# A change to a kernel

A Trainium2 kernel in raw Bass. Each change is traced through the code before it is run; then its result is given, and at the end why.

## The inputs

From the reference program:

~~~python
D_MODEL = 2048
BATCH = 1
SEQ = 256
DEPTH = 1
N_META = 16
RWKV_HEAD = 64
RWKV_HEADS = D_MODEL // RWKV_HEAD
RWKV_DIM = RWKV_HEADS * RWKV_HEAD
DECAY_LORA = 96
ICL_LORA = 96
GATE_LORA = 256
DECAY_SCALE = math.exp(-0.5)
GN_EPS = 64e-5
POOL_WINDOWS = (2, 4, 8, 16)
POOL_GROUPS = len(POOL_WINDOWS)
POOL_DIM = D_MODEL // 2
POOL_GROUP_DIM = POOL_DIM // POOL_GROUPS
N_BRANCHES = 2
RWKV_SPLITS = (RWKV_DIM, RWKV_DIM, RWKV_DIM, DECAY_LORA, ICL_LORA, GATE_LORA)
RWKV_COLS = sum(RWKV_SPLITS)
IN_COLS = RWKV_COLS + POOL_DIM + N_BRANCHES * D_MODEL
PEER_HEADS = 8
PEER_TOPK = 16
N_KEYS = 128
N_EXPERTS = N_KEYS * N_KEYS
PEER_KEY_DIM = 256
PEER_HALF = PEER_KEY_DIM // 2
PEER_BLOCK = 128
DN_ALPHA = (2.0 * DEPTH) ** 0.25
DN_BETA = (8.0 * DEPTH) ** -0.25
LN_EPS = 1e-5
kernel_name = 'hybrid_rwkv7_pool_peer_deepnorm'
_drawn_inputs = setup_inputs
def setup_inputs(seed: int = 0) -> dict:
    key = jax.random.key(seed)
    ks = iter(jax.random.split(key, 40))
    nrm = lambda shape, scale: jax.random.normal(next(ks), shape, jnp.float32) * scale
    uni = lambda shape, lo, hi: jax.random.uniform(next(ks), shape, jnp.float32, lo, hi)
    L, D = DEPTH, D_MODEL
    return {
        'x': nrm((BATCH, SEQ, D), 1.0),
        'meta_tokens': nrm((N_META, D), 1.0),
        'ln_in_g': 1.0 + nrm((D,), 0.05),
        'ln_in_b': nrm((D,), 0.05),
        'w_in': nrm((L, D, IN_COLS), D ** -0.5),
        'mu_shift': uni((L, RWKV_COLS), 0.0, 1.0),
        'w0': uni((L, RWKV_DIM), -4.0, 2.0),
        'w_w2': nrm((L, DECAY_LORA, RWKV_DIM), DECAY_LORA ** -0.5),
        'a0': nrm((L, RWKV_DIM), 0.5),
        'w_a2': nrm((L, ICL_LORA, RWKV_DIM), ICL_LORA ** -0.5),
        'w_g2': nrm((L, GATE_LORA, RWKV_DIM), GATE_LORA ** -0.5),
        'k_k': 0.85 + nrm((L, RWKV_DIM), 0.05),
        'k_a': 1.0 + nrm((L, RWKV_DIM), 0.05),
        'r_k': nrm((L, RWKV_HEADS, RWKV_HEAD), 0.1),
        'gn_g': 1.0 + nrm((L, RWKV_DIM), 0.05),
        'gn_b': nrm((L, RWKV_DIM), 0.05),
        'w_pool': nrm((L, POOL_GROUPS, POOL_GROUP_DIM, POOL_GROUP_DIM), POOL_GROUP_DIM ** -0.5),
        'pool_scale': 1.0 + nrm((L, POOL_DIM), 0.1),
        'b_gate': nrm((L, N_BRANCHES, D), 0.1),
        'w_branch_a': nrm((L, RWKV_DIM, D), RWKV_DIM ** -0.5),
        'w_branch_b': nrm((L, POOL_DIM, D), POOL_DIM ** -0.5),
        'w_out': nrm((L, D, D), DN_BETA * D ** -0.5),
        'ln1_g': 1.0 + nrm((L, D), 0.05),
        'ln1_b': nrm((L, D), 0.05),
        'w_q_peer': nrm((L, D, PEER_HEADS * PEER_KEY_DIM), D ** -0.5),
        'sub_keys': nrm((L, 2, N_KEYS, PEER_HALF), PEER_HALF ** -0.5),
        'u_table': nrm((L, N_EXPERTS, D), D ** -0.5),
        'v_table': nrm((L, N_EXPERTS, D), DN_BETA),
        'ln2_g': 1.0 + nrm((L, D), 0.05),
        'ln2_b': nrm((L, D), 0.05),
    }
def setup_inputs(seed=0):
    import zlib
    import numpy as np
    out = dict(_drawn_inputs(seed))
    spreads = {}
    factors = {}
    for name, (base, spread) in spreads.items():
        noise = np.random.default_rng([zlib.crc32(name.encode()), seed]).standard_normal(out[name].shape)
        drawn = base * np.exp(spread * noise) if base else spread * noise
        out[name] = __import__('jax').numpy.asarray(drawn.astype(out[name].dtype))
    for name, factor in factors.items():
        out[name] = (out[name] * factor).astype(out[name].dtype)
    return out
~~~

## The kernel

This version passes the check below. Parts that the changes do not touch are left out, as marked.

~~~python
import concourse.bass as bass
from concourse import mybir
from contextlib import ExitStack
import numpy as np
F32 = mybir.dt.float32
I32 = mybir.dt.int32
U32 = mybir.dt.uint32
F32R = mybir.dt.float32r
ALU = mybir.AluOpType
ACT = mybir.ActivationFunctionType
AX = mybir.AxisListType
P = 128
D = 2048
KT = D // P
META = 16
SEQ = 256
T = META + SEQ
TT = SEQ // P
HEAD = 64
PAIRS = D // P
CH = 64
NCH = 5
TP = NCH * CH
PAD = TP - T
DECAY_LORA = ICL_LORA = 96
GATE_LORA = 256
DECAY = float(np.exp(-0.5))
# ... lines 28 to 47 left out
HALF = CH // 2
ROW_ALIGN = 512
def constants():
    both = np.zeros((P, NKEPT + NCONST), np.float32)
    kept, c = both[:, :NKEPT], both[:, NKEPT:]
    p, s = np.arange(P)[:, None], np.arange(P)[:, None] % CH
    kept[:, C_ID:C_ID + P] = np.eye(P)
    c[:, C_ONES:C_ONES + P] = p // HEAD == np.arange(P)[None] // HEAD
    c[:, C_SCAN:C_SCAN + TP] = np.arange(TP)[None] % CH != 0
    t = np.arange(CH)[None]
    c[:, C_SU:C_SU + CH] = s < t
    c[:, C_IU:C_IU + CH] = s <= t
    u, q = np.arange(HALF)[None], np.arange(P)[:, None] % HALF
    c[:, C_M1:C_M1 + HALF] = (q % 2 == 0) & (u == q + 1)
    c[:, C_M1 + HALF:C_M1 + CH] = u == q
    c[:, C_IST:C_IST + CH] = s == t
    c[:, C_LEV:C_LEV + CH] = (s // HALF == t // HALF) & (s < t)
    for i in range(1, LEVELS):
        b = 1 << i
        c[:, C_LEV + CH * i:C_LEV + CH * (i + 1)] = (s // b % 2 == 1) & (t // b == s // b - 1)
    c[:, C_CEN:C_CEN + CH] = (s == t) - 1.0 / HEAD
# ... lines 69 to 71 left out
(V_MUR, V_MUK, V_MUV, V_W0, V_A0, V_KK, V_KA, V_RK, V_GNG, V_GNB, V_BG0, V_BG1,
 V_OMR, V_OMK, V_OMV, V_W0H, V_A0H, V_KAH, V_KAC) = range(19)
NRAW, NVEC = 12, 19
class Core:
# ... lines 76 to 91 left out
    def ps(self, name, shape, ctx):
        return ctx.enter_context(self.nc.psum_tensor(name, shape, F32))
    def open_weights(self, w, ctx):
# ... lines 95 to 99 left out
        self.halves = [(W, h, i * D + b * P) for b in range(PAIRS) for i in range(3) for h in range(2)]
# ... lines 101 to 105 left out
    def open_routing(self):
# ... lines 107 to 109 left out
        self.rs = self.over("norm_rs", [P, TT, 4], small + 224)
# ... lines 111 to 123 left out
        self.ef, self.ex = self.over("expert_sides", [P, 2, TOPK], small + 640), self.over("expert_f", [P, TOPK], small + 768)
# ... lines 125 to 164 left out
    def round_half(self, act, g):
        wait(act, self.s_used, g - 2)
        act.wait_ge(self.s_raw[g % 3], 16 * (g // 3) + 16)
        self.nc.scalar.copy(self.w_high[g % 3][:].bitcast(F32R), self.w_raw[g % 3][:]).then_inc(self.s_rounded, 1)
# ... lines 169 to 171 left out
def wait(eng, sem, value):
    if not isinstance(value, int) or value > 0:
        eng.wait_ge(sem, value)
# ... lines 175 to 178 left out
def split(nc, high, low, x):
# ... lines 180 to 185 left out
        mm = nc.tensor.matmul(out, a.bitcast(F32R), b.bitcast(F32R), start=start and n == 0, stop=stop and n == 2)
    return mm
def front_stage(k, w):
    nc = k.nc
    with ExitStack() as ctx:
# ... lines 191 to 195 left out
        stats, mv, rs = sb("ln_stats", [P, 3, 4, 6]), sb("ln_mean_var", [P, 3, 2]), sb("ln_rstd", [P, 3, 2])
# ... lines 197 to 205 left out
        pp = [k.ps(f"lora_project{i}", [P, T], ctx) for i in range(4)]
        s_meta, s_x = k.sem("in_meta"), [k.sem("in_x0"), k.sem("in_x1")]
        s_id, s_gb_raw, s_gb_turn, s_gb = k.sem("in_identity"), k.sem("in_ln_rows"), k.sem("in_ln_turned"), k.sem("in_ln_vectors")
        s_const, s_zero, s_raw, s_pv, s_om = (k.sem(f"in_{n}") for n in ("const", "zero", "raw", "vectors_turned", "one_minus_mu"))
# ... lines 210 to 237 left out
        def _(pool):
# ... lines 239 to 248 left out
            for r in rows:
                done = 0
                while done < r.shape[0]:
                    n = min(r.shape[0] - done, P - at % P)
                    pool.dma_start(raw[at % P:at % P + n, at // P, :], r[done:done + n, :]).then_inc(s_raw, 16)
                    done, at = done + n, at + n
# ... lines 255 to 258 left out
        def _(pe):
# ... lines 260 to 317 left out
            for kt in range(KT):
# ... lines 319 to 321 left out
                mm = product(nc, k.project[0][:, 0:T], (k.w_high[g][:, kh, :], k.w_rest[g][:, kh, :]),
# ... lines 323 to 326 left out
        def _(act):
# ... lines 328 to 336 left out
            def round_lora(g, own=slice(0, POOL0 - LORA0)):
                act.wait_ge(s_w[g], 16)
                return nc.scalar.copy(lhigh[:, QK * g:QK * g + QK, own].bitcast(F32R), lraw[:, QK * g:QK * g + QK, own])
# ... lines 340 to 342 left out
            nc.scalar.activation(scrap, k.h[:, 0, :], ACT.Copy, accum_out=total).then_inc(s_sum, 1)
            act.wait_ge(s_sum, 1)
            nc.scalar.activation(minus_mean, total, ACT.Copy, scale=-1.0 / D).then_inc(s_sum, 1)
            root(0)
            act.wait_ge(s_sum, 2)
            nc.scalar.activation(scrap, k.h[:, 0, :], ACT.Square, bias=minus_mean, accum_out=squares).then_inc(s_squares, 1)
# ... lines 349 to 351 left out
            nc.scalar.activation(shift, minus_mean, ACT.Copy, scale=rs[:, 1, 1:2]).then_inc(s_first_root, 1)
            act.wait_ge(s_first_root, 2)
            for q in range(4):
                x = k.h[:, 0, 512 * q:512 * q + 512]
                nc.scalar.activation(x, x, ACT.Identity, scale=rs[:, 1, 1:2], bias=shift).then_inc(s_first, 1)
                if q == 1:
                    act.wait_ge(s_gb_turn, 1)
                    nc.scalar.copy(gb[:], pv[:, 256:256 + 2 * KT]).then_inc(s_gb, 1)
            root(1)
            act.wait_ge(s_gb, 1)
            for n, (t, q) in enumerate(PIECES):
# ... lines 363 to 371 left out
                for j in range(4):
                    kt = 4 * q + j
                    ins = nc.scalar.activation(turned[t][:, kt, :], tp[(n + 1) % 3][:, j * P:(j + 1) * P], ACT.Identity,
                                               scale=gb[:, kt:kt + 1], bias=gb[:, KT + kt:KT + kt + 1])
# ... lines 376 to 379 left out
            def own(n):
# ... lines 381 to 383 left out
                nc.scalar.activation(k.lora[0:c, i, :], pp[i][0:c, :], ACT.Copy, scale=k.om_lora[0:c, i:i + 1]).then_inc(s_own, 1)
# ... lines 385 to 398 left out
        def _(dve):
# ... lines 400 to 463 left out
            v.tensor_copy(k.vec[:, 0:8, :], pv[:, 0:P].rearrange("p (v r) -> p v r", r=16))
            v.tensor_copy(k.vec[:, 8:NRAW, :], pv[:, P:P + 64].rearrange("p (v r) -> p v r", r=16))
# ... lines 466 to 468 left out
            v.tensor_scalar(k.vec[:, V_OMR:V_OMV + 1, :], k.vec[:, V_MUR:V_MUV + 1, :], -1.0, 1.0, ALU.mult, ALU.add)
            v.tensor_scalar(k.vec[:, V_W0H:V_A0H + 1, :], k.vec[:, V_W0:V_A0 + 1, :], 0.5, None, ALU.mult)
            v.tensor_scalar(k.vec[:, V_KAH, :], k.vec[:, V_KA, :], 0.5, None, ALU.mult)
            v.tensor_scalar(k.vec[:, V_KAC, :], k.vec[:, V_KA, :], -0.5, 1.0, ALU.mult, ALU.add)
            for g in range(3):
                k.rest_half(dve, g)
            def mix(n):
# ... lines 476 to 478 left out
                v.scalar_tensor_tensor(out=k.lora[0:c, i, 1:T], in0=pp[i][0:c, 0:T - 1], scalar=k.mu_lora[0:c, i:i + 1],
                                       in1=k.lora[0:c, i, 1:T], op0=ALU.mult, op1=ALU.add).then_inc(s_mix, 1)
            def residual(g, op, t):
                v.tensor_tensor(k.h[:, t, :], k.h[:, t, :], g, op)
            dve.wait_ge(s_wide, 32)
            dve.wait_ge(s_turn, 1 + 4 * TT)
            residual(gam, ALU.mult, 0)
            mix(0)
            residual(gam, ALU.mult, 1)
            mix(1)
            d()
            residual(bet, ALU.add, 0)
            mix(2)
# ... lines 492 to 516 stand in the diff
CARRIED = (1, 2, 3)
STREAM = ("split", "f", "e")
def schedule(order, units):
    for b in range(-1, PAIRS + 5):
        for name, i, stage in order:
            p = b - stage
            if 0 <= p < (PAIRS + 5 if name in STREAM else PAIRS):
                units[name](i, p, p % 2)
def pool_window(nc, a, scratch, length):
    n, d = nc.vector, nc.vector.drain
    x, size, c0, at = a, 1, 0, 0
    d()
    while size < length:
        y = scratch[at]
        n.tensor_tensor(y[:, c0 + size:T], x[:, c0 + size:T], x[:, c0:T - size], ALU.add)
        d()
        x, c0, size, at = y, c0 + size, 2 * size, 1 - at
    return n.scalar_tensor_tensor(out=a[:, META:], in0=x[:, META:T], scalar=1.0 / length, in1=a[:, META:], op0=ALU.mult, op1=ALU.subtract)
def rwkv_stage(k, w):
    nc = k.nc
    with ExitStack() as ctx:
# ... lines 538 to 544 left out
        sg, am, cs, csm = sb("decay_sigmoid", [P, TP]), sb("rate", [P, TP]), sb("decay_sum", [P, TP]), sb("decay_sum_prev", [P, TP])
        pe_, pi, pm = sb("decay_prod", [P, TP]), sb("decay_prod_inv", [P, TP]), sb("decay_prod_prev", [P, TP])
        kn, sq, rn = sb("k_for_norm", [P, TP]), sb("k_square", [P, TP]), sb("k_rnorm", [P, TP])
        k2, t1, rk = sb("k_mixed", [P, TP]), sb("k_scale", [P, TP]), sb("r_k_prod", [P, TP])
        gate, bon = three("gate", [P, SEQ]), three("bonus", [P, SEQ])
        ast, rst = two("A_st", [P, NCH, CH]), three("R_st", [P, NCH, CH])
        bst, kst, vst = (sb(n, [P, NCH, CH]) for n in ("B_st", "K_st", "V_st"))
        ends = two("chunk_decay", [P, NCH])
        ltd, lto, zs = (sb(n, [P, NCH, CH]) for n in ("LT_diag", "LT_off", "Z_st"))
        xs, yz = sb("X_blocks", [P, NCH, HALF]), sb("Y_LX_blocks", [P, 2, NCH, HALF])
        yb, lx = yz[:, 0], yz[:, 1]
        mt, ys = two("MT_st", [P, NCH, CH]), two("Y_st", [P, NCH, CH])
        rbk, tok = two("RBKT_st", [P, 8, CH]), two("BKV_by_token", [P, 3 * NCH - 2, CH])
        rhs, u, spc, s = sb("rhs", [P, CH]), sb("U", [P, CH]), sb("S_decayed", [P, CH]), two("S", [P, CH])
        yc, ysq, rstd = sb("y", [P, SEQ]), sb("y_square", [P, SEQ]), sb("y_rstd", [P, SEQ])
        pr = k.project
        low = k.ps("low_rank", [P, 512], ctx)
        inv = [k.ps(f"invert{i}", [P, 512], ctx) for i in range(3)]
        ch = [k.ps(f"chain{i}", [P, 512], ctx) for i in range(2)]
        c3 = lambda t, n=CH: t.rearrange("p (c t) -> p c t", t=n)
        names = ("lora_w", "own", "shifted", "lora_mm", "sig", "csum", "exps",
# ... lines 566 to 573 stand in the diff
        turn, center = k.const[:, C_IST:C_IST + CH], k.const[:, C_CEN:C_CEN + CH]
        upper, lower = k.const[:, C_BLK:C_BLK + 1], k.const[:, C_BLK + 1:C_BLK + 2]
        heads = (slice(0, HEAD), slice(HEAD, P))
        real = slice(PAD, TP)
        flat = lambda t: t[:].rearrange("p c t -> p (c t)")[:, real]
        rhs_ps, u_ps, var_ps = ch[0][:, 0:CH], ch[0][:, CH:2 * CH], ch[0][:, 256:512]
        s_ps, y_ps = inv[0][:, TP:TP + CH], ch[1][:, P:P + SEQ]
        def mask(c0, n):
            return k.const[:, c0:c0 + CH].rearrange("p (c t) -> p c t", c=1).to_broadcast((P, n, CH))
        def block_mask(c0, n):
            return k.const[:, c0:c0 + HALF].rearrange("p (c t) -> p c t", c=1).to_broadcast((P, n, HALF))
        def by_head(out, wts, x, start=True, stop=True):
            for h in heads:
                mm = nc.tensor.matmul(out[h], wts[h], x[h], start=start, stop=stop)
            return mm
        def by_token(par, n, c):
            return tok[par][:, n * (NCH - 1) + c, :]
        def chunks(i):
            return range(1 if (1 << i) >= META else 0, NCH)
# ... lines 593 to 595 left out
        def _(sp):
            for b in range(PAIRS):
# ... lines 598 to 603 left out
            for g in range(PAIRS * 6, k.merge_at + GATES + 3):
                k.load_half(sp, g)
        @block.gpsimd
        def _(pool):
            for t in (*ast, bst, kst, vst):
                nc.gpsimd.memset(t[:, 0, 0:PAD], 0.0).then_inc(q["zero"], 1)
            nc.gpsimd.memset(eps[:], GN_EPS).then_inc(q["zero"], 1)
        @block.tensor
        def _(pe):
            at, lead = [KT], [KT]
            def f(n, b, par):
                for _ in range(n):
# ... lines 616 to 627 left out
                    mm = product(nc, pr[tile % 2][:, 0:T - t0], (k.w_high[g % 3][:, kh, :], k.w_rest[g % 3][:, kh, :]),
                                 (k.hT_high[:, kt, t0:T], k.hT[:, kt, t0:T]), kt == 0, kt == KT - 1)
# ... lines 630 to 632 left out
            def lw(_, p, par):
# ... lines 634 to 636 left out
                nc.tensor.matmul(low[:, 0:T], ww2[:], k.lora[0:DECAY_LORA, 0, :], start=True, stop=True).then_inc(q["lora_mm"], 1)
            def la(_, p, par):
                wait(pe, q["sig"], p * 3 + 1)
                nc.tensor.matmul(low[:, 0:T], wa2[:], k.lora[0:ICL_LORA, 1, :], start=True, stop=True).then_inc(q["lora_mm"], 1)
            def lg(_, p, par):
                wait(pe, q["sig"], p * 3 + 2)
                for j in range(2):
                    mm = nc.tensor.matmul(low[:, 0:SEQ], wg2[:, j, :], k.lora[:, 2 + j, META:T], start=(j == 0), stop=(j == 1))
                mm.then_inc(q["lora_mm"], 1)
            def nm(_, p, par):
                wait(pe, q["sig"], p * 3 + 3)
                wait(pe, q["ksq"], p + 1)
                nc.tensor.matmul(low[:, 0:T], ones, sq[:, real], start=True, stop=True).then_inc(q["norm"], 1)
            def bo(_, p, par):
# ... lines 651 to 665 stand in the diff
                for n, lhs in enumerate((bst, kst)):
                    for c in range(1, NCH):
                        m = n * (NCH - 1) + c - 1
                        mm = by_head(inv[1][:, m * CH:(m + 1) * CH], lhs[:, c, :], rst[p % 3][:, c, :])
                mm.then_inc(q["gram2"], 1)
            order = [(n, c) for n in range(3) for c in range(NCH if n == 2 else NCH - 1)]
            def t(j, p, par):
                if j:
                    wait(pe, q["tok"], p * 2 + j)
                else:
                    wait(pe, q["st"], p + 1)
                    wait(pe, q["vst"], p + 1)
                for m, (n, c) in enumerate(order[8 * j:8 * j + 8]):
                    mm = by_head(low[:, m * CH:(m + 1) * CH], (bst, kst, vst)[n][:, c, :], center if n == 2 else turn)
                mm.then_inc(q["tok_mm"], 1)
            def Z(i, p, par):
# ... lines 682 to 687 left out
                if i == LEVELS - 1:
                    wait(pe, q["off"], p + 1)
                for c in chunks(i):
                    mm = by_head(inv[2][:, c * HALF:(c + 1) * HALF], (lto if i == LEVELS - 1 else ltd)[:, c, :], xs[:, c, :])
                mm.then_inc(q["Z"], 1)
            def T_(i, p, par):
                wait(pe, q["Zst"], p * 5 + i)
                wait(pe, q["Y"], p * LEVELS + i)
                if i == 1:
                    wait(pe, q["rbr"], p + 1)
                for c in chunks(i):
                    if i in CARRIED:
                        mm = by_head(inv[1][:, c * CH:(c + 1) * CH], zs[:, c, :], yz[:, :, c, :])
                    else:
                        mm = by_head(inv[1][:, c * HALF:(c + 1) * HALF], zs[:, c, :], yb[:, c, :])
                mm.then_inc(q["WT"], 1)
# ... lines 704 to 709 stand in the diff
                    output(c - 1, p, par)
                if c:
                    wait(pe, q["S"], p * 4 + c)
                    mm = by_head(rhs_ps, ast[par][:, c, :], s[c % 2], start=False)
                mm.then_inc(q["rhs"], 1)
            def output(c, p, par):
                if c == 1:
                    wait(pe, q["Yc"], p)
                y = y_ps[:, (c - 1) * CH:c * CH]
                by_head(y, s[c % 2], rst[p % 3][:, c, :], stop=False)
                by_head(y, by_token(par, 2, c), rbk[par][:, NCH - 2 + c, :], start=False, stop=False)
                by_head(y, u, rbk[par][:, c - 1, :], start=False).then_inc(q["Yo"], 1)
            def u_(c, p, par):
                wait(pe, q["rhsc"], p * 5 + c + 1)
                wait(pe, q["Y"], p * LEVELS + LEVELS)
                by_head(u_ps, ys[par][:, c, :], rhs).then_inc(q["U"], 1)
            def s_(c, p, par):
                wait(pe, q["Uc"], p * 5 + c + 1)
                if c < NCH - 1:
                    if c == 0:
                        wait(pe, q["off"], min(p + 2, PAIRS))
                    by_head(s_ps, by_token(par, 1, c), by_token(par, 2, c), stop=False)
                    by_head(s_ps, by_token(par, 0, c), u, start=False).then_inc(q["Snew"], 1)
                else:
# ... lines 734 to 739 stand in the diff
            f(3 * KT, PAIRS + 5, 0)
        @block.scalar
        def _(act):
            def sp_(u, b, par):
                if 3 <= b * 6 + u < k.merge_at + 2:
                    k.round_half(act, b * 6 + u)
            def e(i, p, par):
                if p >= PAIRS:
                    return
                o = (V_OMR, V_OMK, V_OMV)[i]
                t = (r, kx, v)[i][par]
                if i == 0:
                    wait(act, q["st"], p - 1)
                    wait(act, q["rst"], p - 1)
                wait(act, k.s_used, p * 6 + 2 * i + 2)
                nc.scalar.activation(t[:, real], pr[(3 * p + i) % 2][:, 0:T], ACT.Copy, scale=k.vec[:, o, p:p + 1]).then_inc(q["own"], 1)
            def kn_(_, p, par):
                wait(act, q["shifted"], p * 3 + 3)
                wait(act, q["st"], p)
                nc.scalar.activation(kn[:, real], kx[par][:, real], ACT.Copy, scale=k.vec[:, V_KK, p:p + 1])
            def sq_(_, p, par):
# ... lines 761 to 774 stand in the diff
                nc.scalar.activation(sg[:, real], low[:, 0:T], ACT.Tanh, scale=0.5, bias=k.vec[:, V_W0H, p:p + 1]).then_inc(q["sig"], 1)
                wait(act, q["sig"], p * 3 + 1)
                nc.scalar.activation(sg[:, real], sg[:, real], ACT.Copy, scale=0.5, bias=0.5).then_inc(q["sg"], 1)
            def la(_, p, par):
                wait(act, q["st"], p)
                wait(act, q["lora_mm"], p * 3 + 2)
                nc.scalar.activation(am[:, real], low[:, 0:T], ACT.Tanh, scale=0.5, bias=k.vec[:, V_A0H, p:p + 1]).then_inc(q["sig"], 1)
            def lg(_, p, par):
# ... lines 783 to 793 stand in the diff
                wait(act, q["st"], p)
                wait(act, q["norm"], p + 1)
                nc.scalar.activation(rn[:, real], low[:, 0:T], ACT.Sqrt).then_inc(q["nroot"], 1)
            def ab(_, p, par):
                wait(act, q["shifted"], p * 3 + 3)
                wait(act, q["tok"], p * 2)
                nc.scalar.copy(flat(vst), v[par][:, real]).then_inc(q["vst"], 1)
            def t(j, p, par):
                wait(act, q["tok_mm"], p * 2 + j + 1)
                n = min(8, 3 * NCH - 2 - 8 * j) * CH
                dst = tok[par][:].rearrange("p a b -> p (a b)")[:, 8 * j * CH:8 * j * CH + n]
                nc.scalar.copy(dst, low[:, 0:n]).then_inc(q["tok"], 1)
# ... lines 806 to 814 stand in the diff
            def y(_, p, par):
                wait(act, q["done"], p)
                wait(act, q["Yo"], p * 4 + 4)
                nc.scalar.activation(ysq[:], y_ps, ACT.Square).then_inc(q["sqr"], 1)
                nc.scalar.copy(yc[:], y_ps).then_inc(q["Yc"], 1)
            def lo(_, p, par):
                wait(act, q["Z"], p * 2)
                wait(act, q["maskT"], p + 1)
                nc.scalar.activation(lto[:], c3(inv[0][:, 0:TP]), ACT.Copy, scale=upper).then_inc(q["off"], 1)
            def yf(_, p, par):
                wait(act, q["Y"], p * LEVELS + LEVELS - 1)
                nc.scalar.activation(ys[par][:, :, 0:HALF], yb[:], ACT.Copy, scale=upper)
                nc.scalar.activation(ys[par][:, :, HALF:CH], yb[:], ACT.Copy, scale=lower).then_inc(q["Yfull"], 1)
            def gv(_, p, par):
                wait(act, q["done"], p)
                wait(act, q["var"], p + 1)
                nc.scalar.activation(rstd[:], var_ps, ACT.Sqrt, scale=1.0 / HEAD, bias=eps[:, 0:1]).then_inc(q["vsqrt"], 1)
                if p == PAIRS - 1:
                    k.round_half(act, k.merge_at + 2)
                    k.round_half(act, k.merge_at + 3)
            def ge(_, p, par):
# ... lines 836 to 842 stand in the diff
        @block.vector
        def _(dve):
            d, n = nc.vector.drain, nc.vector
            def rest(u, b, par):
                if 3 <= b * 6 + u < k.merge_at + 2:
                    k.rest_half(dve, b * 6 + u)
            def window(j):
                pool_window(nc, k.pool_in[:, j, :], r, POOL_WINDOWS[j // 2])
            def e(i, p, par):
                tile = 3 * p + i
                if p >= PAIRS:
                    if tile < k.merge_at // 2:
                        dve.wait_ge(k.s_used, 2 * tile + 2)
                        n.tensor_copy(k.pool_in[:, tile - 3 * PAIRS, :], pr[tile % 2][:, 0:T]).then_inc(q["shifted"], 1)
                    if (p - PAIRS, i) in WINDOWS_AT:
                        for j in range(2):
                            window(2 * WINDOWS_AT.index((p - PAIRS, i)) + j)
# ... lines 860 to 863 left out
                n.scalar_tensor_tensor(out=t, in0=pr[tile % 2][:, 0:T - 1], scalar=k.vec[:, m, p:p + 1], in1=t,
                                       op0=ALU.mult, op1=ALU.add).then_inc(q["shifted"], 1)
            def la(_, p, par):
                wait(dve, q["sg"], p + 1)
                n.tensor_tensor_scan(cs[:, real], k.const[:, C_SCAN + PAD:C_SCAN + TP], sg[:, real], 0.0, ALU.mult, ALU.add)
                d()
                n.tensor_tensor(csm[:, real], cs[:, real], sg[:, real], ALU.subtract).then_inc(q["csum"], 1)
            def lk(_, p, par):
                wait(dve, q["rate"], p + 1)
                n.tensor_tensor(k2[:, real], kx[par][:, real], t1[:, real], ALU.mult)
                d()
                n.scalar_tensor_tensor(out=rk[:, CH:TP], in0=r[par][:, CH:TP], scalar=k.vec[:, V_RK, p:p + 1], in1=k2[:, CH:TP],
                                       op0=ALU.mult, op1=ALU.mult).then_inc(q["rk"], 1)
            def nr(_, p, par):
                d()
                wait(dve, q["nroot"], p + 1)
                n.tensor_scalar(rn[:, real], rn[:, real], 1e-12, None, ALU.max)
                d()
                n.reciprocal(rn[:, real], rn[:, real])
            def bo(_, p, par):
                wait(dve, q["bonus"], p + 1)
                n.tensor_tensor(bon[p % 3][:], low[:, 0:SEQ], v[par][:, CH:TP], ALU.mult).then_inc(q["bonr"], 1)
            def ks(_, p, par):
                d()
                wait(dve, q["exps"], p + 1)
                n.tensor_tensor(flat(kst), k2[:, real], pi[:, real], ALU.mult).then_inc(q["kst"], 1)
            def rs(_, p, par):
                wait(dve, q["exps"], p + 1)
                wait(dve, q["Yo"], (p - 1) * 4)
                n.tensor_tensor(rst[p % 3][:, 1:], c3(r[par][:, CH:TP]), c3(pe_[:, CH:TP]), ALU.mult).then_inc(q["rst"], 1)
            def kb(_, p, par):
                d()
                n.tensor_tensor(kn[:, real], kn[:, real], rn[:, real], ALU.mult)
                d()
                n.scalar_tensor_tensor(out=k2[:, real], in0=am[:, real], scalar=1.0, in1=kn[:, real], op0=ALU.add, op1=ALU.mult)
                n.tensor_tensor(flat(ast[par]), kn[:, real], pm[:, real], ALU.mult)
# ... lines 900 to 905 stand in the diff
                wait(dve, q["gram"], p * 2 + 2)
                n.tensor_tensor(mt[par][:], c3(inv[2][:, 0:TP]), mask(C_SU, NCH), ALU.mult).then_inc(q["mtr"], 1)
            def rb(_, p, par):
                wait(dve, q["gram2"], p + 1)
                n.tensor_tensor(rbk[par][:], c3(inv[1][:]), mask(C_IU, 8), ALU.mult).then_inc(q["rbr"], 1)
            def Z(i, p, par):
                if i == 0:
                    d()
                    n.tensor_tensor(yb[:], ltd[:, :, 0:HALF], ltd[:, :, HALF:CH], ALU.add)
                    d()
                    n.tensor_tensor(yb[:], yb[:], block_mask(C_M1, NCH), ALU.mult)
                    d()
                    n.tensor_tensor(yb[:], yb[:], block_mask(C_M1 + HALF, NCH), ALU.add).then_inc(q["Y"], 1)
# ... lines 919 to 921 left out
                wait(dve, q["Z"], p * 2 + (1 if i == 1 else 2))
                n0 = chunks(i).start
                if i == 1:
                    n.transpose(blocks(lx), inv[2][:, 0:NCH * HALF])
                expand(i, c3(inv[2][:, n0 * HALF:NCH * HALF], HALF))
            def expand(i, z):
                c0 = chunks(i).start
                z = z.rearrange("p c (b t) -> p c b t", b=1).to_broadcast((P, NCH - c0, 2, HALF))
                level = k.const[:, C_LEV + CH * i:C_LEV + CH * (i + 1)].rearrange("p (c b t) -> p c b t", c=1, b=2).to_broadcast((P, NCH - c0, 2, HALF))
                n.tensor_tensor(zs[:, c0:].rearrange("p c (b t) -> p c b t", b=2), z, level, ALU.mult).then_inc(q["Zst"], 1)
            def blocks(x, c0=0):
                return x[:, c0:, :].rearrange("p c t -> p (c t)")
            def T_(i, p, par):
                wait(dve, q["WT"], p * 5 + i)
                c0 = chunks(i).start
                if i in CARRIED:
                    both = inv[1][:, 0:TP].rearrange("p (c b t) -> p b c t", b=2, t=HALF)
                    n.tensor_tensor(yz[:], yz[:], both, ALU.add).then_inc(q["Y"], 1)
                    d()
                    n.transpose(blocks(xs), blocks(lx))
                    d()
                    expand(i + 1, xs[:, chunks(i + 1).start:, :])
                    return
                add = c3(inv[1][:, c0 * HALF:NCH * HALF], HALF)
                if i == LEVELS - 1:
                    wait(dve, q["Yfull"], p + 1)
                    y = ys[par][:, c0:, HALF:CH]
                    n.tensor_tensor(y, y, add, ALU.add).then_inc(q["Y"], 1)
                    return
# ... lines 951 to 961 stand in the diff
                        ins = n.scalar_tensor_tensor(out=new, in0=s_ps, scalar=end, in1=spc[:], op0=ALU.mult, op1=ALU.add)
                    else:
                        ins = n.tensor_scalar(new, s_ps, end, None, ALU.mult)
                    ins.then_inc(q["S"], 1)
                    if p == PAIRS - 1 and c in (2, 3):
                        window(c + 2)
            def ge(_, p, par):
                if p == PAIRS - 1:
                    window(6)
                wait(dve, q["vsqrt"], p + 1)
                n.reciprocal(rstd[:], rstd[:])
                if p == PAIRS - 1:
                    k.rest_half(dve, k.merge_at + 2)
            def go(_, p, par):
                d()
                n.scalar_tensor_tensor(out=yc[:], in0=yc[:], scalar=k.vec[:, V_GNG, p:p + 1], in1=rstd[:], op0=ALU.mult, op1=ALU.mult)
                d()
                n.scalar_tensor_tensor(out=yc[:], in0=yc[:], scalar=k.vec[:, V_GNB, p:p + 1], in1=bon[p % 3][:], op0=ALU.add, op1=ALU.add)
                d()
                wait(dve, q["sig"], p * 3 + 3)
                n.tensor_tensor(yc[:], yc[:], gate[p % 3][:], ALU.mult).then_inc(q["y"], 1)
            def gy(_, p, par):
                if p == PAIRS - 1:
                    k.rest_half(dve, k.merge_at + 3)
                wait(dve, q["yhigh"], p + 1)
# ... lines 987 to 993 stand in the diff
    nc.vector.drain()
    nc.vector.bn_aggr(mv, stats)
    nc.vector.drain()
    nc.vector.tensor_scalar(rs[:, 0:1], mv[:, 1:2], LN_EPS, None, ALU.add)
    nc.vector.drain()
    return nc.vector.reciprocal(rs[:, 1:2], rs[:, 0:1])
def norm_refine(nc, rs):
    y, t = rs[:, 2:3], rs[:, 3:4]
    nc.vector.tensor_scalar(t, y, y, rs[:, 0:1], ALU.mult, ALU.mult)
    nc.vector.drain()
# ... lines 1004 to 1015 left out
def merge_stage(k, w):
    nc = k.nc
    groups = len(POOL_WINDOWS)
    with ExitStack() as ctx:
# ... lines 1020 to 1025 left out
        earlier = list(k.sems)
        s_wm, s_mix, s_window = [k.sem(f"pool_wm{g}") for g in range(groups)], k.sem("pool_mixed"), k.sem("pool_window")
        sums = [k.const[:, i * T:(i + 1) * T] for i in range(2)]
# ... lines 1029 to 1050 left out
        def _(pe):
# ... lines 1052 to 1063 left out
            def mix():
                for g in range(groups):
# ... lines 1066 to 1068 left out
                    for j in range(2):
                        for i in range(2):
                            mm = nc.tensor.matmul(mixed(2 * g + j), wm[:, g, i, j * P:(j + 1) * P], k.pool_in[:, 2 * g + i, META:T],
                                                  start=(i == 0), stop=(i == 1))
                        mm.then_inc(s_mix, 1)
            h = (k.hT_high[:, :, META:T], k.hT[:, :, META:T])
# ... lines 1075 to 1094 left out
        def _(act):
            for m in range(KT):
                for j, (n, h) in enumerate(parts):
# ... lines 1098 to 1100 left out
                    if j == 0 and m:
                        act.wait_ge(s_sum, m)
                        nc.scalar.copy(k.mT_high[:, m - 1, :].bitcast(F32R), gt[(m - 1) % 2][:, 0, :]).then_inc(s_high, 1)
                    if n < 2 and h == 1:
                        wait(act, s_done, m - 1)
                        act.wait_ge(k.s_used, g + 1)
                        nc.scalar.activation(gt[m % 2][:, n, :], ps[m % 2][n][:, 0:SEQ], ACT.Sigmoid,
                                             bias=k.vec[:, V_BG0 + n, m:m + 1]).then_inc(s_gate, 1)
                    if m == KT - 1 and (n, h) == (2, 0):
                        act.wait_ge(k.s_used, gates_read)
                        for i in range(2):
                            act.wait_ge(k.s_out_w[i], 16)
                            nc.scalar.copy(out_parts[i][0].bitcast(F32R), k.out_raw[i][:]).then_inc(k.s_out_round, 1)
                    if m == 0 and j == 3:
                        for y in range(2 * groups):
                            act.wait_ge(s_mix, y // 2 * 2 + 2)
                            nc.scalar.activation(k.ybT_high[:, y, :].bitcast(F32R), mixed(y), ACT.Copy,
                                                 scale=k.pool_scale[:, y:y + 1]).then_inc(s_yb_high, 1)
            act.wait_ge(s_sum, KT)
            nc.scalar.copy(k.mT_high[:, KT - 1, :].bitcast(F32R), gt[(KT - 1) % 2][:, 0, :]).then_inc(s_high, 1)
# ... lines 1121 to 1160 left out
def exps(k, act, h, t):
    act.wait_ge(k.s_shift, routed(h, t))
    k.nc.scalar.activation(k.gates[:, t, h, :], k.gates[:, t, h, :], ACT.Exp).then_inc(k.s_exp, 1)
# ... lines 1164 to 1177 left out
def experts(k, h, t, j, side=TOPK):
    v, d, n = k.nc.vector, k.nc.vector.drain, j.stop - j.start
    pf, hot, ef, ex = k.pf[:, :, j], k.hot[:, :, j, 0:side], k.ef[:, :, j], k.ex[:, j]
# ... lines 1181 to 1195 left out
    v.scalar_tensor_tensor(out=ex, in0=ef[:, 0], scalar=float(N_KEYS), in1=ef[:, 1], op0=ALU.mult, op1=ALU.add)
    d()
    return v.tensor_copy(k.idx[:, t, h, j], ex)
# ... lines 1199 to 1241 left out
def route(k, dve, h, t):
    v, d = k.nc.vector, k.nc.vector.drain
    sv, si, sif, cand, tv, ti, pij, pf, hot, ef, ex = k.sv, k.si, k.sif, k.cand, k.tv, k.ti, k.pij, k.pf, k.hot, k.ef, k.ex
# ... lines 1245 to 1266 left out
    v.scalar_tensor_tensor(out=ex[:], in0=ef[:, 0], scalar=float(N_KEYS), in1=ef[:, 1], op0=ALU.mult, op1=ALU.add)
    d()
    v.tensor_copy(k.idx[:, t, h, :], ex[:]).then_inc(k.s_idx, 1)
def out_stage(k, w):
# ... lines 1271 to 1274 left out
    with ExitStack() as ctx:
# ... lines 1276 to 1399 left out
        def scalar(act):
            def rounded(g):
# ... lines 1402 to 1405 left out
                nc.scalar.copy(wh[g % 4].bitcast(F32R), raw[g % 2][:]).then_inc(s_round, 1)
# ... lines 1407 to 1409 left out
            def turned(c):
                act.wait_ge(s_tp, c + 1)
                for j in range(4):
                    kt = 4 * c + j
                    nc.scalar.activation(k.h1T[:, kt, 0:P], tp[(c + 1) % 2][:, j * P:(j + 1) * P], ACT.Copy,
                                         scale=k.h1T[:, kt, P:P + 1]).then_inc(s_tc, 1)
            for g in range(2, QUARTERS):
# ... lines 1417 to 1419 left out
                if g == 8:
                    act.wait_ge(s_key_turn, 1)
                    nc.scalar.copy(k.kT[:], tp[0][:, 0:2 * P].rearrange("p (s c) -> p s c", s=2)).then_inc(s_key, 1)
                    nc.scalar.copy(k.h1T[:, :, GB], tp[0][:, 2 * P:2 * P + 2 * KT].rearrange("p (c k) -> p k c", c=2)).then_inc(s_key, 1)
# ... lines 1424 to 1430 left out
            for i in range(2):
                nc.scalar.copy(k.qT[i][:, 0:P + 2], raw_query[i][:, 0:P + 2]).then_inc(s_q, 1)
            act.wait_ge(s_side_mm, 1)
            nc.scalar.copy(side, tp[0][0:2, 0:2 * P].rearrange("p (s c) -> p s c", s=2)).then_inc(s_side, 1)
            for i in range(2):
                act.wait_ge(s_smm, i + 1)
                nc.scalar.activation(k.sc[:, 0, i, :], score[i], ACT.Copy, scale=k.rs[:, 0, 2:3]).then_inc((k.s_one_side, k.s_s)[i], 1)
# ... lines 1438 to 1478 left out
def route_peer_stage(k, w, out):
# ... lines 1480 to 1489 left out
    with ExitStack() as ctx:
# ... lines 1491 to 1501 left out
        gam, bet, stats, mv, rs = k.gam, k.bet, k.stats, k.mv, k.rs
# ... lines 1503 to 1526 left out
        WRITE = ((0, 1, 2, 3), (2, 3, 0, 1))
# ... lines 1528 to 1678 left out
        def scalar(act):
            def query(h):
                for i in range(2):
                    act.wait_ge(s_qmm, 2 * h + i + 1)
                    act.wait_ge(s_smm, h)
                    nc.scalar.copy(k.qT[i][:], pq[i][:, 0:SEQ]).then_inc(s_q, 1)
            def scores(h, t):
# ... lines 1686 to 1688 left out
                for i in range(2):
                    ins = nc.scalar.copy(k.sc[:, t, i, :], pk[i][:, t * P:(t + 1) * P])
                ins.then_inc(s_s, 1)
            def turned(t):
                for q4 in range(4):
                    act.wait_ge(s_tp, 4 * t + q4 + 1)
                    nc.scalar.copy(k.h1T[:, 4 * q4:4 * q4 + 4, t * P:(t + 1) * P],
# ... lines 1696 to 1700 left out
            def second_tile():
                turned(1)
                gelu(0)
                for i in range(2):
                    act.wait_ge(s_qmm, i + 1)
                    nc.scalar.copy(k.qT[i][:, P:SEQ], pq[i][:, P:SEQ]).then_inc(s_q, 1)
# ... lines 1707 to 1709 left out
            def diagonal(u):
                act.wait_ge(s_weight, u + 1)
                for n in range(UNIT * u, UNIT * (u + 1)):
                    if n >= RD:
                        act.wait_ge(s_added, n - RD + 1)
                    nc.scalar.activation(dg[n % RD], ident, ACT.Copy, scale=weights(n, n + 1)).then_inc(s_diag, 1)
# ... lines 1716 to 1720 left out
            for u in range(UNITS):
# ... lines 1722 to 1740 left out
                if u in WIDE_COPY:
                    i = WIDE_COPY.index(u)
                    for c in range(4):
                        act.wait_ge(s_row, 4 * i + c + 1)
                        nc.scalar.copy((gam, bet)[i][:, quarter(c)], late[c][:]).then_inc(s_wide, 1)
# ... lines 1746 to 1872 left out
def program(nc, w, out):
    ctx = ExitStack()
    with ctx:
# ... lines 1876 to 1883 left out
        k.hT_high = k.sb("hT_high", [P, KT, T], align=ROW_ALIGN)
        with ExitStack() as front:
            k.const = k.sb("constants", [P, NCONST], ctx=front)
            k.vec = k.sb("vectors", [P, NVEC, PAIRS], ctx=front)
# ... lines 1888 to 1890 left out
            k.hT = k.sb("hT", [P, KT, T], ctx=front)
            k.lora = k.sb("lora", [P, 4, T], ctx=front)
# ... lines 1893 to 1897 left out
            k.pool_in = k.sb("pool_in", [P, POOL_DIM // P, T], ctx=front)
# ... lines 1899 to 1909 left out
            k.s_out_round, k.s_out_split, k.s_out_used = (k.sem(f"out_{n}", kept=True) for n in ("rounded", "split", "used"))
# ... lines 1911 to 1953 left out
~~~

## The check

Each version is built for the chip and then run in the instruction-level simulator with its race detector on. The run must end, and the outputs must be finite and agree with the reference within bounds. A version can fail by a data race, a semaphore race, a deadlock, NaN or inf, wrong values, a read of memory that it has not written, or a refusal by the build. The simulator fills memory that was never written with NaN and refuses most reads of bytes that still belong to an earlier tile.

## Change 1, to the kernel above

~~~diff
--- before.py
+++ after.py
@@ -492,25 +492,27 @@
             residual(bet, ALU.add, 1)
             mix(3)
 PE_ORDER = (
-    ("t", 1, 2), ("rb", 0, 2), ("u", 0, 3), ("lw", 0, 1), ("f", 10, 0), ("s", 0, 3), ("Z", 1, 2), ("r", 1, 3), ("la", 0, 1),
-    ("f", 3, 0), ("T", 1, 2), ("u", 1, 3), ("lg", 0, 1), ("f", 3, 0), ("s", 1, 3), ("r", 2, 3), ("T", 2, 2), ("u", 2, 3),
-    ("nm", 0, 1), ("f", 6, 0), ("s", 2, 3), ("r", 3, 3), ("T", 3, 2), ("u", 3, 3), ("f", 8, 0), ("s", 3, 3), ("r", 4, 3),
-    ("T", 4, 2), ("u", 4, 3), ("bo", 0, 1), ("f", 8, 0), ("s", 4, 3), ("Z", 5, 2), ("t", 0, 1), ("gv", 0, 3), ("f", 10, 0),
-    ("T", 5, 2), ("gr", 0, 1), ("r", 0, 2),
+    ("t", 1, 2), ("u", 0, 3), ("Z", 1, 2), ("gv", 0, 4), ("lw", 0, 1), ("f", 10, 0),
+    ("s", 0, 3), ("T", 1, 2), ("r", 1, 3), ("la", 0, 1), ("f", 6, 0),
+    ("u", 1, 3), ("T", 2, 2), ("s", 1, 3), ("r", 2, 3), ("lg", 0, 1), ("f", 10, 0),
+    ("u", 2, 3), ("T", 3, 2), ("s", 2, 3), ("r", 3, 3), ("nm", 0, 1), ("f", 11, 0),
+    ("u", 3, 3), ("T", 4, 2), ("s", 3, 3), ("r", 4, 3), ("bo", 0, 1), ("f", 11, 0),
+    ("u", 4, 3), ("Z", 5, 2), ("gr", 0, 1), ("s", 4, 3), ("T", 5, 2), ("t", 0, 1), ("gr", 1, 1), ("r", 0, 2), ("rb", 0, 1),
 )
 ACT_ORDER = (
-    ("sq", 0, 1), ("ge", 0, 4), ("lg", 0, 1), ("r", 2, 3), ("kn", 0, 1), ("e", 0, 0), ("ex", 0, 1), ("split", 4, 0),
-    ("u", 2, 3), ("nm", 0, 1), ("r", 3, 3), ("u", 3, 3), ("r", 4, 3), ("split", 5, 0), ("split", 0, -1),
-    ("e", 1, 0), ("u", 4, 3), ("yc", 0, 3), ("en", 0, 1), ("yf", 0, 2), ("gv", 0, 3), ("split", 1, -1), ("t", 0, 1), ("t", 1, 1),
-    ("r", 0, 2), ("e", 2, 0), ("u", 0, 2), ("lo", 0, 1), ("split", 2, -1), ("lw", 0, 0), ("la", 0, 0), ("r", 1, 2), ("lt", 0, 0),
-    ("ab", 0, 0), ("split", 3, -1), ("u", 1, 2),
+    ("lo", 0, 2), ("t", 1, 2), ("u", 0, 3), ("e", 2, 1), ("gv", 0, 4), ("lw", 0, 1), ("split", 3, 0), ("ab", 0, 1), ("sq", 0, 1),
+    ("r", 1, 3), ("kn", 0, 1), ("la", 0, 1), ("lt", 0, 1), ("e", 0, 0), ("ge", 0, 4),
+    ("u", 1, 3), ("split", 4, 0), ("r", 2, 3), ("ex", 0, 1), ("lg", 0, 1), ("split", 5, 0),
+    ("u", 2, 3), ("r", 3, 3), ("nm", 0, 1), ("split", 0, -1),
+    ("u", 3, 3), ("r", 4, 3), ("e", 1, 0), ("split", 1, -1), ("yf", 0, 2),
+    ("u", 4, 3), ("split", 2, -1), ("yc", 0, 3), ("t", 0, 1), ("r", 0, 2),
 )
 DVE_ORDER = (
-    ("ge", 0, 4), ("split", 2, 0), ("go", 0, 4), ("s", 0, 3), ("e", 2, 1), ("rb", 0, 2), ("Z", 1, 2), ("la", 0, 1),
-    ("T", 1, 2), ("gy", 0, 4), ("s", 1, 3), ("lk", 0, 1), ("split", 3, 0), ("T", 2, 2), ("s", 2, 3),
-    ("e", 0, 0), ("ks", 0, 1), ("T", 3, 2), ("split", 4, 0), ("s", 3, 3), ("nr", 0, 1), ("T", 4, 2),
-    ("bo", 0, 1), ("kb", 0, 1), ("rs", 0, 1), ("split", 5, 0), ("split", 0, -1), ("e", 1, 0), ("Z", 5, 2),
-    ("split", 1, -1), ("T", 5, 2), ("gr", 0, 1), ("Z", 0, 1), ("gm", 0, 1),
+    ("rb", 0, 2), ("Z", 1, 2), ("split", 2, 0), ("ge", 0, 4), ("e", 2, 1), ("s", 0, 3), ("r", 1, 3), ("T", 1, 2),
+    ("go", 0, 4), ("split", 3, 0), ("la", 0, 1), ("s", 1, 3), ("r", 2, 3), ("T", 2, 2), ("gy", 0, 4), ("lk", 0, 1), ("split", 4, 0), ("e", 0, 0),
+    ("s", 2, 3), ("r", 3, 3), ("T", 3, 2), ("ks", 0, 1), ("split", 5, 0), ("nr", 0, 1),
+    ("s", 3, 3), ("T", 4, 2), ("bo", 0, 1), ("kb", 0, 1), ("rs", 0, 1), ("e", 1, 0), ("split", 0, -1),
+    ("Z", 5, 2), ("gr", 0, 1), ("T", 5, 2), ("Z", 0, 1), ("gm", 0, 1), ("split", 1, -1),
 )
 WINDOWS_AT = ((1, 0), (1, 2))
 GATES = 4
@@ -566,8 +568,7 @@
                  "ksq", "norm", "nroot", "rk", "bonus", "bonr", "st", "kst", "vst", "endc", "gram",
                  "maskT", "off", "mtr", "gram2", "rbr", "tok_mm", "tok", "X", "Y", "Z", "Zst", "WT", "Yfull",
                  "rhs", "rhsc", "U", "Uc", "Snew", "S", "Yo", "Yc", "sqr", "var", "vsqrt",
-                 "done", "zero", "rst", "y", "yhigh", "sg", "rate", "exp1",
-                 "spc")
+                 "done", "zero", "rst", "y", "yhigh", "sg", "rate")
         q = {n: k.sem(f"r_{n}") for n in names}
         n_zero = 6
         ones = k.const[:, C_ONES:C_ONES + P]
@@ -651,15 +652,16 @@
                 wait(pe, q["nroot"], p + 1)
                 wait(pe, q["rk"], p + 1)
                 nc.tensor.matmul(low[:, 0:SEQ], ones, rk[:, CH:TP], start=True, stop=True).then_inc(q["bonus"], 1)
-            def gr(_, p, par):
+            def gr(i, p, par):
                 wait(pe, q["st"], p + 1)
-                wait(pe, q["kst"], p + 1)
-                wait(pe, q["Zst"], p * 5)
-                wait(pe, q["off"], p)
-                for n, lhs in ((0, bst), (2, kst)):
-                    for c in range(NCH):
-                        mm = by_head(inv[n][:, c * CH:(c + 1) * CH], lhs[:, c, :], ast[par][:, c, :])
-                    mm.then_inc(q["gram"], 1)
+                if i:
+                    wait(pe, q["kst"], p + 1)
+                    wait(pe, q["Zst"], p * 5)
+                else:
+                    wait(pe, q["off"], p)
+                for c in range(NCH):
+                    mm = by_head(inv[2 * i][:, c * CH:(c + 1) * CH], (bst, kst)[i][:, c, :], ast[par][:, c, :])
+                mm.then_inc(q["gram"], 1)
             def rb(_, p, par):
                 wait(pe, q["rst"], p + 1)
                 wait(pe, q["Y"], p * LEVELS)
@@ -704,6 +706,7 @@
             def r_(c, p, par):
                 if c == 0:
                     wait(pe, q["tok"], p * 2 + 2)
+                if c == 1:
                     wait(pe, q["vsqrt"], p)
                 mm = by_head(rhs_ps, mt[par][:, c, :], by_token(par, 2, c), stop=(c == 0))
                 if c > 1:
@@ -734,6 +737,8 @@
                     output(c, p, par)
             def gv(_, p, par):
                 wait(pe, q["sqr"], p + 1)
+                if p + 1 < PAIRS:
+                    wait(pe, q["Uc"], p * 5 + 6)
                 nc.tensor.matmul(var_ps, ones, ysq[:], start=True, stop=True).then_inc(q["var"], 1)
             schedule(PE_ORDER, {"f": f, "lw": lw, "la": la, "lg": lg, "nm": nm, "bo": bo, "gr": gr, "rb": rb, "t": t,
                                 "Z": Z, "T": T_, "r": r_, "u": u_, "s": s_, "gv": gv})
@@ -761,14 +766,6 @@
                 wait(act, q["shifted"], p * 3 + 3)
                 wait(act, q["norm"], p)
                 nc.scalar.activation(sq[:, real], kx[par][:, real], ACT.Square, scale=k.vec[:, V_KK, p:p + 1]).then_inc(q["ksq"], 1)
-            def lt(_, p, par):
-                wait(act, q["sig"], p * 3 + 2)
-                nc.scalar.activation(t1[:, real], am[:, real], ACT.Identity, scale=k.vec[:, V_KAH, p:p + 1],
-                                     bias=k.vec[:, V_KAC, p:p + 1]).then_inc(q["rate"], 1)
-            def en(_, p, par):
-                wait(act, q["S"], (p - 1) * 4)
-                wait(act, q["exp1"], p + 1)
-                nc.scalar.copy(ends[par][:], pe_[:, CH - 1::CH]).then_inc(q["endc"], 1)
             def lw(_, p, par):
                 wait(act, q["csum"], p)
                 wait(act, q["lora_mm"], p * 3 + 1)
@@ -783,11 +780,16 @@
                 wait(act, q["done"], p - 2)
                 wait(act, q["lora_mm"], p * 3 + 3)
                 nc.scalar.copy(gate[p % 3][:], low[:, 0:SEQ]).then_inc(q["sig"], 1)
+            def lt(_, p, par):
+                wait(act, q["rk"], p)
+                wait(act, q["sig"], p * 3 + 2)
+                nc.scalar.activation(t1[:, real], am[:, real], ACT.Identity, scale=k.vec[:, V_KAH, p:p + 1],
+                                     bias=k.vec[:, V_KAC, p:p + 1]).then_inc(q["rate"], 1)
             def ex(_, p, par):
                 wait(act, q["endc"], p)
                 wait(act, q["rst"], p)
                 wait(act, q["csum"], p + 1)
-                nc.scalar.activation(pe_[:, real], cs[:, real], ACT.Exp, scale=-DECAY).then_inc(q["exp1"], 1)
+                nc.scalar.activation(pe_[:, real], cs[:, real], ACT.Exp, scale=-DECAY)
                 nc.scalar.activation(pi[:, real], cs[:, real], ACT.Exp, scale=DECAY)
                 nc.scalar.activation(pm[:, real], csm[:, real], ACT.Exp, scale=-DECAY).then_inc(q["exps"], 1)
             def nm(_, p, par):
@@ -806,9 +808,6 @@
             def r_(c, p, par):
                 wait(act, q["rhs"], p * 5 + c + 1)
                 nc.scalar.copy(rhs[:], rhs_ps).then_inc(q["rhsc"], 1)
-                if 0 < c < NCH - 1:
-                    wait(act, q["S"], p * 4 + c)
-                    nc.scalar.activation(spc[:], s[c % 2][:], ACT.Copy, scale=ends[par][:, c:c + 1]).then_inc(q["spc"], 1)
             def u_(c, p, par):
                 wait(act, q["U"], p * 5 + c + 1)
                 nc.scalar.copy(u[:], u_ps).then_inc(q["Uc"], 1)
@@ -836,7 +835,7 @@
                 wait(act, q["y"], p + 1)
                 nc.scalar.copy(k.ya_high[:, p, :].bitcast(F32R), yc[:]).then_inc(q["yhigh"], 1)
             wait(act, q["zero"], n_zero)
-            schedule(ACT_ORDER, {"split": sp_, "e": e, "kn": kn_, "sq": sq_, "lt": lt, "en": en, "lw": lw, "la": la, "lg": lg, "ex": ex, "nm": nm, "ab": ab, "t": t,
+            schedule(ACT_ORDER, {"split": sp_, "e": e, "kn": kn_, "sq": sq_, "lw": lw, "la": la, "lt": lt, "lg": lg, "ex": ex, "nm": nm, "ab": ab, "t": t,
                                  "r": r_, "u": u_, "yc": y, "gv": gv, "ge": ge, "lo": lo, "yf": yf})
             for g in range(k.merge_at + 4, k.merge_at + GATES + 2):
                 k.round_half(act, g)
@@ -900,6 +899,7 @@
                 d()
                 n.scalar_tensor_tensor(out=flat(bst), in0=k2[:, real], scalar=-0.5, in1=pi[:, real], op0=ALU.mult, op1=ALU.mult).then_inc(q["st"], 1)
             def gr(_, p, par):
+                n.tensor_copy(ends[par][:], pe_[:, CH - 1::CH]).then_inc(q["endc"], 1)
                 wait(dve, q["gram"], p * 2 + 1)
                 n.tensor_tensor(ltd[:], c3(inv[0][:, 0:TP]), mask(C_LEV, NCH), ALU.mult).then_inc(q["maskT"], 1)
             def gm(_, p, par):
@@ -951,11 +951,13 @@
                 n.tensor_tensor(yb[:, c0:], yb[:, c0:], add, ALU.add).then_inc(q["Y"], 1)
                 d()
                 n.transpose(blocks(xs, c0), blocks(yb, c0)).then_inc(q["X"], 1)
+            def r_(c, p, par):
+                if 0 < c < NCH - 1:
+                    d()
+                    n.tensor_scalar(spc[:], s[c % 2][:], ends[par][:, c:c + 1], None, ALU.mult)
             def s_(c, p, par):
                 if c < NCH - 1:
-                    wait(dve, q["endc"], p + 1)
-                    if c:
-                        wait(dve, q["spc"], p * 3 + c)
+                    d()
                     wait(dve, q["Snew"], p * 4 + c + 1)
                     end, new = ends[par][:, c:c + 1], s[(c + 1) % 2][:]
                     if c:
@@ -987,7 +989,7 @@
                 rest_bits(n, k.ya_rest[:, p, :], yc[:], k.ya_high[:, p, :]).then_inc(q["done"], 1)
             wait(dve, q["zero"], n_zero)
             schedule(DVE_ORDER, {"split": rest, "e": e, "la": la, "lk": lk, "nr": nr, "bo": bo, "ks": ks, "rs": rs, "kb": kb,
-                                 "gr": gr, "gm": gm, "rb": rb, "Z": Z, "T": T_, "s": s_, "ge": ge, "go": go, "gy": gy})
+                                 "gr": gr, "gm": gm, "rb": rb, "Z": Z, "T": T_, "r": r_, "s": s_, "ge": ge, "go": go, "gy": gy})
             for g in range(k.merge_at + 4, k.merge_at + GATES + 1):
                 k.rest_half(dve, g)
 def norm_variance(nc, stats, mv, rs):
~~~

### Trace

1. The hunks, in order.
- Orders: all three rewritten. PE "gv" moves to stage 4, "gr" splits in two, "rb" moves to stage 1. ACT loses "en". DVE gains "r".
- names: drops "exp1", "spc".
- PE gr(i): writes inv[0] or inv[2]; waits split.
- PE r_: the "vsqrt" wait moves from c == 0 to c == 1; bank ch[0].
- PE gv: new wait on "Uc".
- ACT lt moved, with a new wait on "rk"; en removed; ex loses the "exp1" increment; r_ loses the spc write.
- DVE gr gains the copy pe_ to ends with "endc".
- DVE r_ writes spc; s_ swaps the "endc" and "spc" waits for a drain.
- DVE dictionary gains "r".

2. Counts per pair. In trip b a unit handles p = b − stage. The f sums: old 10+3+3+6+8+8+10 = 48, new 10+6+10+11+11 = 48. ACT splits 3,4,5 (stage 0) and 0,1,2 (stage −1) give six halves; DVE 2..5 and 0,1 give six. "gram" counts two per pair, inv[0] first, matching DVE waits p*2+1 and p*2+2. ACT r 0..4 and u 0..4 all appear. "endc" counts one per pair. No printed line uses a dropped name.

3. ends and pe_. ACT ex(p) writes pe_, incrementing "exps" on its last activation. DVE ks and rs wait exps ≥ p+1 before gr(p) in trip p+1, so the copy follows. ex(p+1) waits endc ≥ p+1, closing the overwrite. Readers of ends[par] for p are DVE s_ and r_ in trip p+3; the next write, gr(p+2), comes later in that trip on the same engine, with drains in kb between. The removed "S" wait of en is thereby covered. The write in trip p+1 is drained long before the reads.

4. spc. DVE order: s(0) writes s[1]; r(1) `d()` then spc from s[1]; s(1) `d()` then reads spc; likewise c = 2, 3. r(1), r(2), r(3) each follow s(c−1) and precede s(c). Drains sit on both sides, and spc is now private to DVE.

5. Bank ch[0] (rhs_ps, u_ps, var_ps). Trip b on PE: u(0,b−3), gv(b−4), r(1,b−3). u(0) waits rhsc, so ACT read rhs_ps. gv(p) waits Uc ≥ 5p+6, which is ACT u(0,p+1) finished: the copy of u_ps is done. r(1,p+1) waits vsqrt ≥ p+1, so ACT gv(p) has read var_ps. For p = 15 the Uc wait is skipped; sqr ≥ 16 follows ACT u(4,15) and yc. ACT order u(0), gv, r(1) is consistent, with no cycle. r(0,q) at the end of trip q+2 lost its vsqrt wait; vsqrt for q−2 was awaited by r(1,q−1) earlier in that trip. Does r(0,q) collide with ACT u(4,q−1)? PE s(4) waits Uc ≥ 5(q−1)+5 just before. Closed. gv's start flag falls outside any open rhs group, since r(0) stops at once.

6. Bank inv[0] (Gram of bst, s_ps). gr(0,p) in trip p+1 waits off ≥ p, met by ACT lo(p−1), first in that trip. DVE gr(p−1) read it earlier; lo waits maskT. s_ps is read by DVE s(3,p−2); PE r(4) waits S ≥ 4(p−2)+4 before gr(0). PE s(0,q) in trip q+3 waits off ≥ q+2, which is lo(q+1), stage 2, trip q+3, at ACT's head. lo(p) waits Z ≥ 2p (Z(5,p−1), previous trip) and maskT. All available.

7. Bank inv[2]. gr(1,p) waits Zst ≥ 5p, the expand of DVE Z(5,p−1), whose PE Z(5,p−1) precedes. DVE gm(p) reads inv[2] in trip p+1. PE Z(1,p) overwrites in trip p+2; its waits are left out. PE r(0,p) reads mt, written by gm; no printed line waits on "mtr". In the passing order r(0,q) of trip q+2 follows T(5,q), which waits Zst 5q+5, from DVE work after gm(q). The new order keeps T(5,2) before r(0,2). Closed. For Z(1,p): PE rb(p) and t(1,p) precede it; the left-out lines of Z decide. In the passing order, DVE Z(0) then gm ended the trip, and before PE Z(1,p) came u(0), s(0); a wait on "mtr" must live in left-out lines, which cannot be confirmed.

8. Bank inv[1]. rb(p) now ends trip p+1, waiting Y ≥ p*LEVELS, the increment of DVE T(5,p−1), which read inv[1]. T(1,p) waits rbr ≥ p+1; DVE rb(p) heads trip p+2. bst and kst are rewritten by DVE ks(p+1), kb(p+1) in trip p+2, after DVE rb(p) waited gram2. PE t(1,p) also reads kst and vst at the head of trip p+2; DVE Z(1,p) waits Z from a later PE matmul, and the Trainium skill, "TensorE: Matmul & The Clock Gate", states matmuls complete in program order. rbk[par] written by DVE rb(p) in trip p+2: last read by output(4,p−2) in trip p+1, before PE rb(p). Closed.

9. Bank low. PE sequence: t(1,b−2), lw, la, lg, nm, bo (b−1), t(0,b−1). t(1,p) waits tok ≥ 2p+1. lw's waits are left out (three lines). ACT t(1) precedes ACT lw, so a wait on tok 2p is satisfiable. t(0,p) waits st ≥ p+1; DVE bo precedes kb, whose drain orders it. ACT ab(p) waits tok ≥ 2p, after ACT t(1,p−1): fine. tok[par] written by ACT t(0,p) in trip p+1: PE t(0) follows s(4,p−2), which reads it. Closed.

10. ACT e(2,p) now in trip p+1: writes v[par], waits s_used 6p+6. PE trip p finishes 48 steps. v[par] last read by DVE bo(p−2) and ACT ab; e(0,p) waited st ≥ p−1, after bo(p−2). DVE e(2,p) follows; the wait in it is left out. ACT ab, sq, kn wait shifted ≥ 3p+3: DVE e(2) needs rb, Z(1), ge(p−3) (vsqrt from ACT gv, earlier). No cycle. Weight ring: split g waits s_used g−2; ACT split(2,−1) in trip b is g = 6b+8, needing used ≥ 6b+6, the end of PE's last f, which needs DVE split(5,0) and shifted counts placed earlier. e(1,b) waits 6b+4, reached in the fourth f (37 ≥ 32), fine. DVE e(0,b) precedes tile 2's start at step 32.

11. t1 and am. lt(p) waits rk ≥ p and sig ≥ 3p+2; sig order lw, la, lg holds. la waits st ≥ p. kn(p) waits st ≥ p; its reader kb(p) is ordered through nroot, from ACT nm later. sg: lw waits csum ≥ p.

12. yc and ysq. ACT yc(p) ends trip p+3, waiting done ≥ p, from DVE gy(p−1) mid-trip, which needs ACT ge(p−1), earlier. ysq overwrite: gv(p−1) on PE finished, as ACT gv waited var. DVE go(p) reads yc: vsqrt comes from ACT gv(p), after the yc copy; both are ScalarE instructions in one queue with several semaphored instructions between. go(p) writes yc after gy(p−1). Tail: ACT gv(15) in trip 19 rounds merge_at+2 and +3, after splits bounded by merge_at+2; trips run to 20.

13. Weighing. No cycle or uncovered access appears in printed lines. The riskiest new access is PE gv writing var_ps in the bank ACT reads for u_ps, closed by `wait(pe, q["Uc"], p * 5 + 6)` and the moved "vsqrt" wait. Residual risk lies in the left-out waits of Z, lw and f. A pass is forecast.

Verdict before the run: it passes the check (chance of passing: 66 in 100).

### Result

The version passed the check. It also gave the right result on a Trainium2 chip.

## Why change 1 passed

A near version failed with a data race:

~~~text
PsumBankConflict: PSUM bank conflict (core 0): Activation READ(chain0) and the earlier PE WRITE(chain0) both use PSUM bank 6, partitions 0-31, and nothing orders them: the earlier instruction is PE instruction #1256 and engine Activation is only synchronized with PE instructions through #1245.
Prior Instruction I-2057 :  PE Matmult wait:S[r_sqr]>=1 out=[dt.float32@chain0_set+256:[[512, 128], [1, 256]]] in=[dt.float32@y_square_set:[[256, 128], [1, 256]], dt.float32@constants_set:[[1154, 128], [1, 128]]] start_tensor_calc=True stop_tensor_calc=True tile_size=(128, 128) tile_position=(0, 0)  update:S[r_var]++1
[cut]
~~~

From that version to this one:

~~~diff
--- before.py
+++ after.py
@@ -738,4 +738,6 @@
             def gv(_, p, par):
                 wait(pe, q["sqr"], p + 1)
+                if p + 1 < PAIRS:
+                    wait(pe, q["Uc"], p * 5 + 6)
                 nc.tensor.matmul(var_ps, ones, ysq[:], start=True, stop=True).then_inc(q["var"], 1)
             schedule(PE_ORDER, {"f": f, "lw": lw, "la": la, "lg": lg, "nm": nm, "bo": bo, "gr": gr, "rb": rb, "t": t,
~~~

The riskiest place is bank `ch[0]`, which holds `rhs_ps`, `u_ps` and `var_ps`. The new PE order puts `("gv", 0, 4)` shortly after `("u", 0, 3)`, so the matmul into `var_ps` for pair p is issued just after the one into `u_ps` for pair p+1.

The Trainium skill, "PSUM — Partial Sum Buffer", states the rule: two engines in one bank and quadrant at once collide, even on different columns.

In the near version `gv` waited only on `sqr`, met a trip earlier. The message names that matmul (`chain0_set+256`, `r_sqr`, `r_var`) and an Activation read of chain0. The reader is cut; by elimination it is `nc.scalar.copy(u[:], u_ps)` for c = 0, which waits only on `U`. The other ScalarE reads of chain0 are ordered against this matmul: the `rhs_ps` copy for c = 0 through the `rhsc` wait of PE `u_(0)`, later `rhs_ps` and `u_ps` copies through `rhs` and `U` counts from matmuls issued after `gv`, and the `var_ps` read through `var`.

The added `wait(pe, q["Uc"], p * 5 + 6)` is count 5(p+1)+1, that copy's increment, so `gv` follows it. The other side is closed by `wait(pe, q["vsqrt"], p)` at c == 1, which holds `r_(1)` until ScalarE has read `var_ps`. The last pair skips the wait; there `sqr` ≥ 16 follows ScalarE's final `u_`.

In the kernel before the change, `gv` came after `s_(4)`, whose `Uc` wait covered the last read of `u_ps`.

The trace in hindsight. The forecast was right, and for the real cause. Step 5 decided it, naming both the `Uc` wait and the moved `vsqrt` wait.

Step 10 holds in "e(0,p) waited st ≥ p−1, after bo(p−2)". In the new ACT order `("e", 2, 1)` for p runs in trip p+1, after `e(0,p)` in trip p, and that `st` count comes from DVE `kb(p−2)`, which follows `bo(p−2)`; the sums 48 and 37 also recount. Step 8 is false in saying that PE `t(1,p)` reads `kst` and `vst`: `order[8:16]` holds only the five `vst` entries, and `bst` and `kst` are read by `t(0,p)`. The slip did not affect the verdict.

Steps 7, 9 and 10 rested on left-out waits in `Z`, `lw`, `f` and the DVE `e`. The simulator pass settles those doubts for the race detector; the chip run gave the right result.

To carry over. When a schedule moves a matmul to another stage, list every tensor that shares its PSUM bank, and find a wait that orders it after the previous cross-engine read and before the next one. Disjoint columns of one bank give no protection.
